# A change to a kernel

A Trainium2 kernel in Tile. Each change is traced through the code before it is run; then its result is given, and at the end why.

## The inputs

From the reference program:

~~~python
D_MODEL = 1024
BATCH = 1
SEQ = 128
DEPTH = 2
DEC_BATCH = 1
DEC_SEQ = 512
PAST_LEN = 128
GRID_W = 64
N_MIXERS = 2
N_POOL_LAYERS = (DEPTH + 1) // 2
N_RET_LAYERS = DEPTH // 2
POOL_WINDOWS = (2, 4, 8, 16)
POOL_GROUPS = 4
POOL_GC = D_MODEL // POOL_GROUPS
RET_HEADS = 4
RET_DK = D_MODEL // RET_HEADS
RET_DV = 2 * RET_DK
RET_HK = RET_HEADS * RET_DK
RET_HV = RET_HEADS * RET_DV
RET_IN = 2 * RET_HK + 2 * RET_HV
RET_CHUNK = 128
D_FF = 4 * D_MODEL
ROPE_BASE = 10000.0
NORM_EPS = 1e-6
GN_EPS = 1e-5
N_MOD = 6
kernel_name = "hybrid_pool_retention_diffusion_step"
_drawn_inputs = setup_inputs
def setup_inputs(seed: int = 0) -> dict:
    key = jax.random.key(seed)
    ks = jax.random.split(key, 20)
    f32 = jnp.float32
    nrm = lambda k, s: jax.random.normal(k, s, f32)
    return {
        "x_prompt": nrm(ks[0], (BATCH, SEQ, D_MODEL)),
        "x_sample": nrm(ks[1], (DEC_BATCH, DEC_SEQ, D_MODEL)),
        "state_ret": 0.5 * nrm(ks[2], (DEC_BATCH, N_RET_LAYERS, 2, RET_HEADS, RET_DK, RET_DV)),
        "c": nrm(ks[3], (DEC_BATCH, D_MODEL)),
        "c_ctx": nrm(ks[4], (D_MODEL,)),
        "w_ada": 0.5 * D_MODEL ** -0.5 * nrm(ks[5], (DEPTH, D_MODEL, N_MOD * D_MODEL)),
        "b_ada": 0.01 * nrm(ks[6], (DEPTH, N_MOD * D_MODEL)),
        "norm_mix_w": 1.0 + 0.05 * nrm(ks[7], (DEPTH, D_MODEL)),
        "norm_mlp_w": 1.0 + 0.05 * nrm(ks[8], (DEPTH, D_MODEL)),
        "pool_w": POOL_GC ** -0.5 * nrm(ks[9], (N_POOL_LAYERS, POOL_GROUPS, POOL_GC, POOL_GC)),
        "pool_b": 0.01 * nrm(ks[10], (N_POOL_LAYERS, POOL_GROUPS, POOL_GC)),
        "pool_scale": 1.0 + 0.1 * nrm(ks[11], (N_POOL_LAYERS, D_MODEL)),
        "ret_w_in": D_MODEL ** -0.5 * nrm(ks[12], (N_RET_LAYERS, D_MODEL, RET_IN)),
        "ret_decay": 5.0 + jnp.arange(RET_HEADS, dtype=f32)[None, None, :]
                     + 0.1 * nrm(ks[13], (N_RET_LAYERS, 2, RET_HEADS)),
        "ret_gn_w": 1.0 + 0.05 * nrm(ks[14], (N_RET_LAYERS, RET_HEADS, RET_DV)),
        "ret_w_out": RET_HV ** -0.5 * nrm(ks[15], (N_RET_LAYERS, RET_HV, D_MODEL)),
        "mlp_w1": D_MODEL ** -0.5 * nrm(ks[16], (DEPTH, D_MODEL, D_FF)),
        "mlp_w2": D_FF ** -0.5 * nrm(ks[17], (DEPTH, D_FF, D_MODEL)),
        "final_norm_w": 1.0 + 0.05 * nrm(ks[18], (D_MODEL,)),
    }
def setup_inputs(seed=0):
    import zlib
    import numpy as np
    out = dict(_drawn_inputs(seed))
    spreads = {}
    factors = {'pool_b': 6.821, 'ret_gn_w': 6.481}
    for name, (base, spread) in spreads.items():
        noise = np.random.default_rng([zlib.crc32(name.encode()), seed]).standard_normal(out[name].shape)
        drawn = base * np.exp(spread * noise) if base else spread * noise
        out[name] = __import__('jax').numpy.asarray(drawn.astype(out[name].dtype))
    for name, factor in factors.items():
        out[name] = (out[name] * factor).astype(out[name].dtype)
    return out
~~~

## The kernel

This version passes the check below. Parts that the changes do not touch are left out, as marked.

~~~python
from contextlib import ExitStack
import numpy as np
import concourse.bass as bass
import concourse.tile as tile
from concourse import mybir
from concourse._compat import with_exitstack
F32 = mybir.dt.float32
F32R = mybir.dt.float32r
I16 = mybir.dt.int16
I32 = mybir.dt.int32
AF = mybir.ActivationFunctionType
ALU = mybir.AluOpType
AX = mybir.AxisListType
PSUM = bass.MemoryType.PSUM
D = 1024
KD = D // 128
SEQ = 128
LAT = 512
GRID_W = 64
ROWS = LAT // GRID_W
DFF = 4096
HEADS = 4
DK = 256
DV = 512
WINDOWS = (2, 4, 8, 16)
NORM_EPS = 1e-6
GN_EPS = 1e-5
TOK = LAT + SEQ
HALF = TOK // 2
HALVES = (slice(0, HALF), slice(HALF, TOK))
PARTS = (((0, slice(0, HALF)),), ((0, slice(0, LAT - HALF)), (1, slice(LAT - HALF, HALF))))
C_ID = 0
C_ROPE = 128
C_N = C_ROPE + 4 * (ROWS + GRID_W)
W_C = 4 * SEQ
W_R = W_C + 4 * GRID_W
SPAN = 2 * ROWS - 2
W_N = W_R + 4 * SPAN
MODES = ("pppp ppvv", "vvgv vgvv", "vvpv vpvg", "vgvg gpvg", "vgpv vpvg")
MODE5 = "s s"
PLAN = ("a2 l a4 w0 a2 w1 v a3 w2 a4 d0 a4 w3 d1 w4 a3 d2 w5 d3 a3 w6 a1 d4 w7 a3 d5 a3 d6 a1 d7",
        "", "a2", "a2", "a2", "a1", "", "", "")
LAG = 1
FIRST = "x x x x x"
LATE = (False, True)
TURN = 5
BACK = 5
OTHER = (0, 4)
AHEAD = 1
FREE = 5
FAST = ((1, 2, 3), (1, 2, 3))
STEPS = (((0, 0, 0, 0, 3, 2, 3, 0), (0, 1, 0, 1, 0, 0, 0, 0)),
         ((), (0, 1, 0, 1, 0, 1, 0, 0)),
         ((), (0, 1, 0, 1, 0, 1, 0, 0)),
         ((), ()))
def constants():
    half, quarter = DK // 2, DK // 4
    freqs = np.float32(10000.0) ** (-np.arange(quarter, dtype=np.float32) / np.float32(quarter))
    freqs = freqs.astype(np.float32)
    tab = np.zeros((128, C_N), np.float32)
    tab[:, C_ID:C_ID + 128] = np.eye(128, dtype=np.float32)
    col = C_ROPE
    for scale in (1.0, DK ** -0.5):
        for n in (ROWS, GRID_W):
            ang = np.arange(n, dtype=np.float32)[None, :] * freqs[:, None]
            c, s = np.cos(ang), np.sin(ang)
            tab[:, col:col + n] = np.concatenate([c, c], 0) * scale
            tab[:, col + n:col + 2 * n] = np.concatenate([-s, s], 0) * scale
            col += 2 * n
    def window(n, w):
        t = np.arange(n)
        lo, hi = np.clip(t - w // 2, 0, n), np.clip(t - w // 2 + w, 0, n)
        return ((t[:, None] >= lo[None, :]) & (t[:, None] < hi[None, :])).astype(np.float32)
    win = np.zeros((128, W_N), np.float32)
    inv = np.zeros((4, TOK), np.float32)
    for g, w in enumerate(WINDOWS):
        p, c, r = window(SEQ, w), window(GRID_W, w), window(ROWS, w)
        win[:, g * SEQ:(g + 1) * SEQ] = p
        win[:, W_C + g * GRID_W:W_C + (g + 1) * GRID_W] = np.concatenate([c, c], 0)
        dist = np.arange(-SPAN // 2 + 1, SPAN // 2 + 1)
        for e in range(2):
            win[64 * e:64 * e + 64, W_R + g * SPAN:W_R + (g + 1) * SPAN] = (
                (e >= dist - w // 2) & (e < dist - w // 2 + w)).astype(np.float32)
        inv[g, :LAT] = (1.0 / (r.sum(0)[:, None] * c.sum(0)[None, :])).reshape(-1)
        inv[g, LAT:] = 1.0 / p.sum(0)
    return tab, win, inv
@with_exitstack
def hybrid_kernel(ctx: ExitStack, tc: tile.TileContext, x_prompt, x_sample, state_ret, c, c_ctx, w_ada, b_ada,
                  norm_mix_w, norm_mlp_w, pool_w, pool_b, pool_scale, ret_w_in, ret_decay, ret_gn_w, ret_w_out,
                  mlp_w1, mlp_w2, final_norm_w, tab, win, inv, y_prompt, y_sample, new_state):
    nc = tc.nc
    V, S, G, T = nc.vector, nc.scalar, nc.gpsimd, nc.tensor
    uid = [0]
    def nm(s):
        uid[0] += 1
        return f"{s}_{uid[0]}"
    const = ctx.enter_context(tc.tile_pool(name="const", bufs=1))
    xp = ctx.enter_context(tc.tile_pool(name="xp", bufs=1))
    hp = ctx.enter_context(tc.tile_pool(name="hp", bufs=1))
    wst = ctx.enter_context(tc.tile_pool(name="wst", bufs=2))
    wsp = ctx.enter_context(tc.tile_pool(name="wsp", bufs=4))
    tmp = ctx.enter_context(tc.tile_pool(name="tmp", bufs=1))
    psum = ctx.enter_context(tc.tile_pool(name="psum", bufs=8, space=PSUM))
    def bank():
        return psum.tile([128, 512], F32, tag="ps", name=nm("ps"))
    def th():
        return t5()[:, 0:HALF]
    def t5():
        return tmp.tile([128, 512], F32, tag="t", name=nm("t"), bufs=7)
    def split(src, hi, lo, sub=V):
        S.copy(hi, src)
        sub.tensor_tensor(lo, src, hi.bitcast(F32), ALU.subtract)
        return hi, lo
    def rsqrt(y, v, t):
        V.tensor_scalar(y.bitcast(I32), v.bitcast(I32), 1, None, ALU.logical_shift_right)
        V.tensor_scalar(y.bitcast(I32), y.bitcast(I32), -1.0, float(0x5f3759df), ALU.mult, ALU.add)
        V.tensor_tensor(t, y, y, ALU.mult)
        V.tensor_tensor(t, t, v, ALU.mult)
        V.scalar_tensor_tensor(t, t, -10.0 / 3.0, t, ALU.add, ALU.mult)
        V.scalar_tensor_tensor(y, t, 5.0, y, ALU.add, ALU.mult)
        V.tensor_tensor(t, y, y, ALU.mult)
        V.scalar_tensor_tensor(t, t, -0.5 * 0.375 ** 3, v, ALU.mult, ALU.mult)
        V.scalar_tensor_tensor(y, t, 1.5 * 0.375, y, ALU.add, ALU.mult)
    extra = []
    def load(src, shape, st=None):
        if not st:
            pool, n = extra[0] if extra else (wst, 2)
            if extra:
                extra.append(extra.pop(0))
            st = pool.tile([128, 2048], F32, tag="wst", name=nm("wst"), bufs=n)
        st = st.rearrange("p (a b) -> p a b", a=shape[0])
        nc.sync.dma_start(out=st, in_=src.rearrange("(k p) n -> p k n", p=128))
        return st
    def split_w(src, sub=V, pool=wsp):
        k, n = src.shape[1:]
        if pool is wsp:
            hi, lo = (pool.tile([128, 1024], F32R, tag=e, name=nm(e), bufs=4) for e in ("whi", "wlo"))
        else:
            both = pool.tile([128, 2048], F32, tag="both", name=nm("both"), bufs=4).bitcast(F32R)
            hi, lo = both[:, 0:1024], both[:, 1024:2048]
        hi, lo = (z.rearrange("p (k n) -> p k n", k=k) for z in (hi, lo))
        return split(src, hi, lo, sub)
    def weights(src, pools=(wsp,), other=0):
        k = src.shape[0] // 128
        wide = 1024 // k
        raw, parts = {}, {}
        def get(j):
            i = j * 128 // wide
            if i not in parts:
                if i // 2 not in raw:
                    raw[i // 2] = load(src[:, i // 2 * 2 * wide:(i // 2 + 1) * 2 * wide], (k, 2 * wide))
                parts[i] = split_w(raw[i // 2][:, :, i % 2 * wide:(i % 2 + 1) * wide], sub=G if i < other else V,
                                   pool=pools[i % len(pools)])
            o = j * 128 % wide
            return [z[:, :, o:o + 128] for z in parts[i]]
        return get
    def mm3(out, w, a, first, last, more=False):
        (wh, wl), (ah, al) = w, a
        T.matmul(out, wh, ah, start=first, stop=False, skip_group_check=more)
        T.matmul(out, wh, al, start=False, stop=False, skip_group_check=more)
        T.matmul(out, wl, ah, start=False, stop=last, skip_group_check=more)
    def gemm(ws, act, h, mid=None):
        out = [bank()[:, 0:HALF] for _ in ws]
        for k in range(len(act)):
            if mid and k == len(act) // 2:
                mid()
            for o, w in zip(out, ws):
                mm3(o, [z[:, k] for z in w], [z[:, HALVES[h]] for z in act[k]], k == 0, k == len(act) - 1)
        return out
    toks = [x_sample[0, 128 * i:128 * i + 128, :] for i in range(4)] + [x_prompt[0]]
    first = tc.tile_pool(name="first", bufs=1)
    fp0 = first.__enter__()
    rc = fp0.tile([16, 128], F32, name="rc")
    nc.scalar.dma_start(out=rc[0:8], in_=c.rearrange("a (n p) -> (a n) p", p=128))
    nc.gpsimd.dma_start(out=rc[8:16], in_=c_ctx.rearrange("(n p) -> n p", p=128))
    tab_sb = const.tile([128, C_N], F32, name="tab_sb")
    nc.scalar.dma_start(out=tab_sb[:, 0:C_ROPE], in_=tab[:, 0:C_ROPE])
    ident = tab_sb[:, C_ID:C_ID + 128]
    ones_d = const.tile([128, 128], F32, name="ones_d")
    V.memset(ones_d, 1.0 / D)
    ones_v = const.tile([128, 128], F32, name="ones_v")
    V.memset(ones_v, 1.0 / DV)
    pc = bank()
    T.transpose(pc[:, 0:16], rc, ident[0:16, 0:16])
    cs = fp0.tile([128, KD, 2], F32, name="cs")
    S.activation(cs, pc[:, 0:16].rearrange("p (c k) -> p k c", c=2), AF.Silu)
    c4 = const.tile([128, KD, 4], F32, name="c4")
    V.memset(c4, 0.0)
    V.tensor_copy(c4[:, :, 0:2], cs)
    chl = const.tile([128, KD, 4], F32R, name="chl")
    V.tensor_copy(chl[:, :, 0:2], cs)
    V.tensor_tensor(chl[:, :, 2:4], cs, chl[:, :, 0:2].bitcast(F32), ALU.subtract)
    vec = const.tile([128, 168], F32, name="vec")
    O_MIX, O_MLP, O_PB, O_PS, O_FN, O_GN, O_B = 0, 16, 32, 40, 48, 56, 72
    def vectors():
        r0 = fp0.tile([72, 128], F32, name="r0")
        r1 = fp0.tile([96, 128], F32, name="r1")
        for o, src in ((O_MIX, norm_mix_w), (O_MLP, norm_mlp_w), (O_PB, pool_b), (O_PS, pool_scale),
                       (O_FN, final_norm_w), (O_GN, ret_gn_w)):
            names = " ".join("abc"[:len(src.shape)])
            flat = src.rearrange(f"{names} -> ({names})") if len(src.shape) > 1 else src
            n = flat.shape[0] // 128
            nc.scalar.dma_start(out=r0[o:o + n, :], in_=flat.rearrange("(n p) -> n p", p=128))
        nc.scalar.dma_start(out=r1, in_=b_ada.rearrange("l (n p) -> (l n) p", p=128))
        pv = bank()
        T.transpose(pv[:, 0:72], r0, ident[0:72, 0:72])
        T.transpose(pv[:, 72:168], r1, ident[0:96, 0:96])
        V.tensor_copy(vec, pv[:, 0:168])
    mod = [[const.tile([128, KD, 2], F32, name=f"mod{i}_{m}") for m in range(6)] for i in range(2)]
    ready = set()
    room = [None, None]
    def ada(works, lag):
        queue, late = [], []
        def products(pa, w, lhs, kk, first, last):
            for k in range(2):
                for j, z in enumerate(w):
                    T.matmul(pa, lhs[:, kk + k, :], z[:, k, :], start=first and k == 0 and j == 0,
                             stop=last and k == 1 and j == len(w) - 1)
            if last:
                row = t5()[0:4]
                S.copy(row, pa)
                return row
        def turn(i, m, q, row):
            pt = bank()
            for k in range(4):
                T.transpose(pt[:, k * 4:k * 4 + 4], row[:, k * 128:(k + 1) * 128], ident[0:4, 0:4])
            V.tensor_reduce(mod[i][m][:, q * 4:q * 4 + 4, :], pt[:, 0:16].rearrange("p (n s c) -> p n c s", s=2, c=2),
                            axis=AX.X, op=ALU.add)
            done(i, m)
        def done(i, m):
            if (i, m) not in half:
                half.add((i, m))
                return
            ob = O_B + i * 48 + m * KD
            bias = vec[:, ob:ob + KD].unsqueeze(2).to_broadcast([128, KD, 2])
            V.tensor_tensor(mod[i][m], mod[i][m], bias, ALU.add)
            ready.add((i, m))
        def sums(acc, w, kk):
            for k in range(2):
                for j in range(2):
                    by = c4[:, kk + k, j:j + 1]
                    if kk + k == 0:
                        V.tensor_scalar(acc[:, j], w[:, k], by, None, ALU.mult)
                    else:
                        V.scalar_tensor_tensor(acc[:, j], w[:, k], by, acc[:, j], ALU.mult, ALU.add)
        def turn_sums(i, m, q, acc):
            for j in range(2):
                pt = bank()
                for k in range(4):
                    T.transpose(pt[:, k * 128:(k + 1) * 128], acc[:, j, k * 128:(k + 1) * 128], ident)
                V.tensor_reduce(mod[i][m][:, q * 4:q * 4 + 4, j], pt.rearrange("p (n k) -> p n k", n=4), axis=AX.X,
                                op=ALU.add)
            done(i, m)
        def issue():
            place, args = queue.pop(0)
            row = products(*args)
            if late:
                turn(*late.pop())
            if row is not None:
                late.append((*place, row))
        def load_all():
            for i, m, _ in works:
                for q in range(2):
                    for p in range(0, 4, 2):
                        col = m * D + q * 512
                        yield load(w_ada[i, p * 256:p * 256 + 512, col:col + 512], (4, 512), room[0] and room[0]())
        half, loads, pieces = set(), [], load_all()
        for i, m, modes in works:
            for q, modes_q in enumerate(modes.split()):
                if modes_q == "s":
                    acc = room[1]()[:, 0:1024].rearrange("p (j n) -> p j n", j=2)
                else:
                    pa = bank()[0:4, :]
                for p in range(4):
# ... lines 275 to 279 left out
                    if modes_q == "s":
                        sums(acc, w, 2 * p)
                        if queue:
                            issue()
# ... lines 284 to 286 left out
                        if p == 3:
                            turn_sums(i, m, q, acc)
                        continue
                    mode = modes_q[p]
# ... lines 291 to 297 left out
        if late:
            turn(*late.pop())
    def ada_sums(works, place):
        for i, m in works:
            for q in range(4):
                col = m * D + q * 256
                w = load(w_ada[i, :, col:col + 256], (8, 256))
                acc = place()
                for k in range(KD):
                    for j in range(2):
                        by = c4[:, k, j:j + 1]
                        if k == 0:
                            V.tensor_scalar(acc[j], w[:, k], by, None, ALU.mult)
                        else:
                            V.scalar_tensor_tensor(acc[j], w[:, k], by, acc[j], ALU.mult, ALU.add)
                yield
                pt = bank()
                for j in range(2):
                    for k in range(2):
                        T.transpose(pt[:, (2 * j + k) * 128:(2 * j + k + 1) * 128], acc[j][:, k * 128:(k + 1) * 128], ident)
                V.tensor_reduce(mod[i][m][:, q * 2:q * 2 + 2, :], pt.rearrange("p (j n k) -> p n j k", j=2, n=2),
                                axis=AX.X, op=ALU.add)
            ob = O_B + i * 48 + m * KD
            V.tensor_tensor(mod[i][m], mod[i][m], vec[:, ob:ob + KD].unsqueeze(2).to_broadcast([128, KD, 2]), ALU.add)
            ready.add((i, m))
    def stepper(gen):
        def step(n=1, until=None):
            while n if until is None else until not in ready:
                try:
                    next(gen)
                except StopIteration:
                    return
                n -= 1
        return step
    def scale_of(i, m, o):
        a = const.tile([128, KD, 2], F32, name=nm("a"))
        V.scalar_tensor_tensor(a, mod[i][m], 1.0, vec[:, o:o + KD].unsqueeze(2).to_broadcast([128, KD, 2]),
                               ALU.add, ALU.mult)
        return a
    xall = xp.tile([128, KD, TOK], F32, name="xall")
    xT = [xall[:, d, :] for d in range(KD)]
    class Squares:
        def __init__(self, ones, eps, late=False):
            self.acc, self.ones, self.n, self.eps = None, ones, 0, eps
            self.late = [] if late else None
            self.v = self.r = None
        def add(self, *ts):
            first = self.n == 0
            sq = tmp.tile([128, HALF], F32, tag="sqacc", name=nm("sqacc"), bufs=2) if first else th()
# ... lines 347 to 355 left out
            elif first:
                self.acc = sq
            elif self.n == 1:
                V.scalar_tensor_tensor(self.acc, sq, self.eps, self.acc, ALU.add, ALU.add)
            else:
                V.tensor_tensor(self.acc, self.acc, sq, ALU.add)
            self.n += 1
        def total(self, left):
            while len(self.late) > left:
                start = self.v is None
                if start:
                    self.v = bank()[:, 0:HALF]
                T.matmul(self.v, self.ones, self.late.pop(0), start=start, stop=left == 0 and not self.late)
        def rstd(self):
# ... lines 370 to 373 left out
            else:
                self.v = bank()[:, 0:HALF]
                T.matmul(self.v, self.ones, self.acc, start=True, stop=True)
            t = th()
            y = tmp.tile([128, HALF], F32, tag="rstd", name=nm("rstd"), bufs=2)
# ... lines 379 to 381 left out
    def h_tiles(d, dt=F32R):
        return [hp.tile([128, TOK], dt, tag=f"h{d}{e}", name=nm(f"h{d}{e}")) for e in "hl"]
    def norm_tile(h, d, r, a, sh, tiles):
        t = th()
        hi, lo = (z[:, HALVES[h]] for z in tiles[d])
        if len(PARTS[h]) > 1:
            f = th()
            V.tensor_tensor(t, xT[d][:, HALVES[h]], r, ALU.mult)
            for j, cols in PARTS[h]:
                S.activation(f[:, cols], t[:, cols], AF.Identity, scale=a[:, d, j:j + 1], bias=sh[:, d, j:j + 1])
            S.copy(hi, f)
            return lambda: V.tensor_tensor(lo, f, hi.bitcast(F32), ALU.subtract)
        for j, cols in PARTS[h]:
            V.scalar_tensor_tensor(t[:, cols], xT[d][:, HALVES[h]][:, cols], a[:, d, j:j + 1], r[:, cols],
                                   ALU.mult, ALU.mult)
            S.activation(hi[:, cols], t[:, cols], AF.Identity, bias=sh[:, d, j:j + 1])
        def low():
            for j, cols in PARTS[h]:
                V.scalar_tensor_tensor(lo[:, cols], t[:, cols], sh[:, d, j:j + 1], hi[:, cols].bitcast(F32),
                                       ALU.add, ALU.subtract)
        return low
    def add_to_x(d, h, ps, gate):
        for j, cols in PARTS[h]:
            x = xT[d][:, HALVES[h]][:, cols]
            V.scalar_tensor_tensor(x, ps[:, cols], gate[:, d, j:j + 1], x, ALU.mult, ALU.add)
    def tail(product, gate, along):
        sqs = [Squares(ones_d, NORM_EPS * D / 128) for _ in range(2)]
        for h in range(2):
            for n in range(KD):
                ps = product(n, h)
                if h == 1:
                    along(n, sqs[0])
                add_to_x(n, h, ps, gate)
                sqs[h].add(xT[n][:, HALVES[h]])
        along(KD, sqs[0])
        return sqs[1]
    def normed(norm):
        r, splits = [], []
        def along(n, sq):
            if n == 0:
                r.append(sq.rstd())
                return
            splits.append(norm(0, n - 1, r[0]))
            for part in splits[:-1] if n < KD else splits:
                part()
            del splits[:-1]
        return along
    def follow(sq, norm, items):
        r = []
        def products(item, h, mid=None):
            return gemm([w() for w in item[0]], item[1], h, mid)
        out = products(items[0], 0, lambda: r.append(sq.rstd()))
        splits = []
        for d in range(KD):
            splits.append(norm(1, d, r[0]))
            if d:
                splits[d - 1]()
        splits[-1]()
        items[0][2](0, out)
        for h in range(2):
            for item in items[1 - h:]:
                item[2](h, products(item, h))
    with tc.tile_pool(name="pool", bufs=1) as pp:
        extra[:] = [(wst, 2), (pp, 3), (pp, 3), (wst, 2), (pp, 3)]
        win_sb = pp.tile([128, W_N], F32, name="win_sb")
        room[1] = lambda: pp.tile([128, 1024], F32, tag="acc", name=nm("acc"), bufs=1)
        astep = stepper(ada([(0, m, modes) for m, modes in zip((1, 0, 2, 4, 3), MODES)], LAG))
        ss = pp.tile([128, 8], F32, name="ss")
        rs = pp.tile([128, 8], F32, name="rs")
        r2 = pp.tile([128, 8], F32, name="r2")
        xt = []
        for word in FIRST.split():
            if word[0] == "a":
                astep(int(word[1:]))
            else:
                i = len(xt)
                xt.append(pp.tile([128, D], F32, name=f"xt{i}"))
                nc.sync.dma_start(out=xt[i], in_=toks[i])
        for i in range(5):
            junk = wsp.tile([128, D], F32R, tag="whi", name=nm("junk"))
            S.activation(junk, xt[i], AF.Square, accum_out=ss[:, i:i + 1])
        def turned(i, copy):
            for b in range(2):
                ps = bank()
                for d in range(4):
                    o = (b * 4 + d) * 128
                    T.transpose(ps[:, d * 128:(d + 1) * 128], xt[i][:, o:o + 128], ident)
                copy(xall[:, b * 4:b * 4 + 4, i * 128:i * 128 + 128], ps.rearrange("p (d t) -> p d t", d=4))
# ... lines 470 to 481 left out
        def group(g):
            iv = pp.tile([128, TOK], F32, tag="iv", name=nm("iv"), bufs=2)
            nc.scalar.dma_start(out=iv, in_=inv[g:g + 1, :].to_broadcast([128, TOK]))
            pm = pp.tile([128, SPAN, GRID_W], F32R, tag="pm", name=nm("pm"), bufs=2)
            r = win_sb[:, W_R + g * SPAN:W_R + (g + 1) * SPAN]
            cw = win_sb[:, W_C + g * GRID_W:W_C + (g + 1) * GRID_W]
            G.tensor_tensor(pm, r.unsqueeze(2).to_broadcast([128, SPAN, GRID_W]),
                            cw.unsqueeze(1).to_broadcast([128, SPAN, GRID_W]), ALU.mult)
            xh, xl = ([t5().rearrange("p (i n) -> p i n", i=2).bitcast(F32R) for _ in range(2)] for _ in range(2))
            for i in range(4):
                split(xt[i][:, g * 256:(g + 1) * 256], xh[i // 2][:, i % 2], xl[i // 2][:, i % 2])
            return iv, pm, xh, xl
# ... lines 494 to 520 left out
        def scaled_diff(d):
            if not a0:
                astep(until=(0, 0))
                a0.append(scale_of(0, 1, O_MIX))
            t = pp.tile([128, TOK], F32, tag="df", name=nm("df"), bufs=2)
# ... lines 526 to 536 left out
        def load_tables():
            nc.sync.dma_start(out=win_sb, in_=win)
            nc.sync.dma_start(out=tab_sb[:, C_ROPE:], in_=tab[:, C_ROPE:])
        def run(plan):
            for word in plan.split():
                {"w": pooled, "d": scaled_diff, "a": astep, "v": vectors, "l": load_tables}[word[0]](*map(int, word[1:]))
        run(PLAN[0])
        astep(until=(0, 2))
        ga = pp.tile([128, KD, 2], F32, name="ga0")
        gb = pp.tile([128, KD, 2], F32, name="gb0")
# ... lines 547 to 553 left out
        pst = wst.tile([128, 2048], F32, tag="wst", name=nm("wst")).rearrange("p (g k n) -> p g k n", g=4, k=2)
        nc.sync.dma_start(out=pst, in_=pool_w[0].rearrange("g (k p) n -> p g k n", p=128))
        for g in range(0, 4, 2):
            hi, lo = (wsp.tile([128, 1024], F32R, tag=e, name=nm(e)).rearrange("p (g k n) -> p g k n", g=2, k=2)
# ... lines 558 to 560 left out
        def pool_get(n):
            return [z[:, n // 2 % 2, :, n % 2 * 128:n % 2 * 128 + 128] for z in pw[n // 4]]
        h0 = []
        def pool_add(n, h):
            add_to_x(n, h, gemm([pool_get(n)], diff[n // 2 * 2:n // 2 * 2 + 2], h)[0], ga)
        sqs = [Squares(ones_d, NORM_EPS * D / 128, late) for late in LATE]
        for h in range(2):
# ... lines 568 to 575 left out
            sqs[h].add(xT[KD - 1][:, HALVES[h]])
        astep(until=(0, 3))
        h0 = [scale_of(0, 4, O_MLP), mod[0][3], [h_tiles(d) for d in range(KD)]]
        norm0 = lambda h, d, r: norm_tile(h, d, r, *h0)
        splits = [norm0(0, 0, r0)]
        for d in range(1, KD):
# ... lines 582 to 588 left out
    def decays():
        dec = th()[:, 0:8]
        y, s, s2, lg, ll, nlg = (const.tile([128, 8], F32, name=f"lg{k}") for k in range(6))
# ... lines 592 to 609 left out
        zeta = const.tile([128, 8], F32, name="zeta")
        npos = const.tile([128, 896], I16, name="npos")
        G.iota(npos, [[1, 896]], base=-384, channel_multiplier=-1)
        ipos = const.tile([128, 2, 512], I16, name="ipos")
        G.iota(ipos[:, 0, :], [[1, 512]], base=1, channel_multiplier=0)
        G.iota(ipos[:, 1, :], [[-1, 512]], base=512, channel_multiplier=0)
        ppos = const.tile([128, 2], F32, name="ppos")
# ... lines 617 to 624 left out
    def mlp(i, sq, norm, hm, step, along):
        with tc.tile_pool(name=f"hid{i}", bufs=1) as hid:
            room[:] = [None, lambda: hid.tile([128, 2048], F32, tag="both", name=nm("both"), bufs=4)]
            blocks = [slice(b * 1024, (b + 1) * 1024) for b in range(4)]
            gets = []
            for cols in blocks:
                gets.append(weights(mlp_w1[i, :, cols], other=OTHER[i] if cols is blocks[0] else 0))
                gets.append(weights(mlp_w2[i, cols], (wsp, hid) if cols is blocks[3] else (wsp,)))
            def get(b, n):
                for o in range(1, AHEAD + 1):
                    if b * 8 + n + o < 64 and not ((b * 8 + n + o) // 16 in FAST[i] and (b * 8 + n + o) // 8 % 2 == 0):
                        gets[(b * 8 + n + o) // 8]((n + o) % 8)
                return gets[b](n)
            def quarters():
                both = [hid.tile([128, 2048], F32, tag="both", name=nm("tq"), bufs=4).bitcast(F32R) for _ in range(4)]
                place = lambda q, t: [both[q][:, (2 * t + e) * HALF:(2 * t + e + 1) * HALF] for e in range(2)]
                part = lambda d, h: [z[:, HALVES[h]] for z in hm[d]]
                for q in range(4):
                    b11, b12, b21, b22 = (th() for _ in range(4))
# ... lines 644 to 657 left out
            def seven(src):
                (a11, a12), (a21, a22) = ([st[:, 4 * e:4 * e + 4] for e in range(2)] for st in (
                    load(src[:, o:o + 256], (8, 256)) for o in (0, 256)))
                def parts():
                    return [wsp.tile([128, 1024], dt, tag=e, name=nm(e), bufs=4).rearrange("p (k n) -> p k n", k=4)
                            for e, dt in (("whi", F32R), ("wlo", F32R))]
# ... lines 664 to 709 left out
            for b in range(4):
                act = [[hid.tile([128, TOK], F32R, tag=f"a{n}{e}", name=nm("a")) for e in "hl"] for n in range(8)]
                def hidden(n, h, ps):
                    r, f = th(), th()
                    S.activation(r, ps, AF.Relu)
                    S.activation(f, r, AF.Square)
                    split(f, *[z[:, HALVES[h]] for z in act[n]])
                def pair(n):
                    def take(h, out):
                        for j, ps in enumerate(out):
                            hidden(n + j, h, ps)
                    return [lambda j=j: get(0, n + j) for j in range(2)], hm, take
                if b == 0:
                    follow(sq, norm, [pair(0), pair(2)])
# ... lines 724 to 739 left out
                if i == 0 and b == 0:
                    step(until=(0, 5))
                if b == 3:
                    room[:] = [None, None]
                    return tail(lambda n, h: gemm([get(7, n)], act, h)[0], mod[i][5], along)
                for n in range(KD):
                    for h in range(2):
                        add_to_x(n, h, gemm([get(2 * b + 1, n)], act, h)[0], mod[i][5])
                    step(STEPS[b][1][n])
    def modulations():
        yield from ada([(0, 5, MODE5)], 0)
        yield from ada_sums([(1, 1), (1, 0)], lambda: [tmp.tile([128, HALF], F32, tag="sqacc", name=nm("acc"),
                                                                bufs=2)[:, 0:256] for _ in range(2)])
    step0 = stepper(modulations())
    h1 = []
    def norm1(h, d, r):
        if not h1:
            step0(until=(1, 0))
            h1.extend([scale_of(1, 1, O_MIX + KD), mod[1][0], [h_tiles(d) for d in range(KD)]])
        return norm_tile(h, d, r, *h1)
    sq = mlp(0, sq, norm0, h0[2], step0, normed(norm1))
    h1t = h1[2]
    with tc.tile_pool(name="ret", bufs=1) as rp:
        def r5():
            return rp.tile([128, 512], F32R, tag="r5", name=nm("r5"), bufs=6)
        lg, nlg, npos, ipos, zeta = tables
        def slots(n, width):
            return [rp.tile([128, TOK], F32R, tag=f"A{n + e}", name=nm("A"))[:, 0:width] for e in range(2)]
        def queries_keys(hd):
            rot, prm = {}, {}
            gets = {}
            for nmq, c0 in (("q", hd * DK), ("k", 1024 + hd * DK)):
                gets[nmq] = weights(ret_w_in[0, :, c0:c0 + 256])
                for t in range(2):
                    parts = slots(4 * (nmq == "k") + 2 * t, LAT)
                    t1 = rp.tile([128, LAT], F32, tag=f"q{t}", name=nm("q")) if nmq == "q" else None
                    prm[nmq, t] = rp.tile([128, SEQ], F32, tag=f"p{nmq}{t}", name=nm("pr"))
                    rot[nmq, t] = (t1, parts)
            def take(nmq, t, h, ps):
                ct = C_ROPE if nmq == "q" else C_ROPE + 144
                t1, parts = rot[nmq, t]
                n = (HALF, LAT - HALF)[h]
                cols = slice(HALF * h, HALF * h + n)
                sw = th()[:, 0:n]
                t1 = th()[:, 0:n] if t1 is None else t1[:, cols]
                S.copy(sw[0:64], ps[64:128, 0:n])
                S.copy(sw[64:128], ps[0:64, 0:n])
                if h == 1:
                    S.activation(prm[nmq, t], ps[:, n:HALF], AF.Copy, scale=1.0 if nmq == "q" else DK ** -0.5)
                rw = slice(HALF // GRID_W * h, HALF // GRID_W * h + n // GRID_W)
                shape = [128, n // GRID_W, GRID_W]
                if t == 0:
                    cb, sb = (tab_sb[:, ct + o:ct + o + 8][:, rw].unsqueeze(2).to_broadcast(shape) for o in (0, 8))
                else:
                    cb, sb = (tab_sb[:, ct + o:ct + o + 64].unsqueeze(1).to_broadcast(shape) for o in (16, 80))
                grid = lambda z: z.rearrange("p (r q) -> p r q", q=GRID_W)
                V.tensor_tensor(grid(t1), grid(ps[:, 0:n]), cb, ALU.mult)
                V.tensor_tensor(grid(sw), grid(sw), sb, ALU.mult)
                V.tensor_tensor(t1, t1, sw, ALU.add)
                split(t1, *[z[:, cols] for z in parts])
            def pair(nmq):
                def take2(h, out):
                    for t, ps in enumerate(out):
                        take(nmq, t, h, ps)
                return [lambda t=t: gets[nmq](t) for t in range(2)], h1t, take2
            def single(nmq, t):
                for h in range(2):
                    take(nmq, t, h, gemm([gets[nmq](t)], h1t, h)[0])
            return (rot, prm), [pair("q"), pair("k")], [(lambda u=u: single(*u)) for u in
                                                         ((nmq, t) for nmq in "qk" for t in range(2))]
        def mean_of(src):
            m = rp.tile([128, 1], F32, tag="cm", name=nm("cm"), bufs=4)
            V.tensor_reduce(m, src, axis=AX.X, op=ALU.add)
            V.tensor_scalar(m, m, -1.0 / DV, None, ALU.mult)
            return m
        def centre(src, hi, lo):
            m = mean_of(src)
            S.activation(hi, src, AF.Identity, bias=m)
            V.scalar_tensor_tensor(lo, src, m, hi.bitcast(F32), ALU.add, ALU.subtract)
            return hi, lo
        def values(hd):
            out = [bank() for _ in range(5)]
            c0 = 2048 + hd * DV
            for e in range(2):
                st = load(ret_w_in[0, e * 512:(e + 1) * 512, c0:c0 + 512], (4, 512))
                for f in range(2):
                    w = split_w(st[:, 2 * f:2 * f + 2])
                    for i in range(5):
                        for k in range(2):
                            hh = [z[:, i * 128:i * 128 + 128] for z in h1t[e * 4 + f * 2 + k]]
                            first, last = e == 0 and f == 0 and k == 0, e == 1 and f == 1 and k == 1
                            T.matmul(out[i], hh[0], w[0][:, k, :], start=first, stop=False)
                            T.matmul(out[i], hh[1], w[0][:, k, :], start=False, stop=False)
                            T.matmul(out[i], hh[0], w[1][:, k, :], start=False, stop=last)
            vs = [centre(out[i], *[rp.tile([128, DV], F32R, tag=f"v{i}{e}", name=nm("v")) for e in "hl"])
                  for i in range(4)]
            vpr = t5()
            vpc = rp.tile([128, DV], F32, tag="vpc", name=nm("vpc"))
            S.copy(vpr, out[4])
            V.tensor_scalar(vpc, vpr, mean_of(vpr), None, ALU.add)
            return vs, split(vpr, t5().bitcast(F32R), t5().bitcast(F32R)), vpc
        def states(hd, prm, vpr):
            pk = bank()
            for t in range(2):
                T.transpose(pk[:, t * 128:(t + 1) * 128], prm["k", t], ident)
            kz = []
            for rr in range(2):
                both = t5().bitcast(F32R)
                hi, lo = both[:, 0:256], both[:, 256:512]
                z = zeta[:, 4 * rr + hd:4 * rr + hd + 1]
                S.activation(hi, pk[:, 0:256], AF.Copy, scale=z)
                V.scalar_tensor_tensor(lo, pk[:, 0:256], z, hi.bitcast(F32), ALU.mult, ALU.subtract)
                kz.append((hi, lo))
            yield
            for rr in range(2):
                for t in range(2):
                    pst = bank()
                    mm3(pst, [z[:, t * 128:(t + 1) * 128] for z in kz[rr]], vpr, True, True)
                    so = t5()
                    S.copy(so, pst)
                    nc.gpsimd.dma_start(out=new_state[0, 0, rr, hd, t * 128:(t + 1) * 128, :], in_=so)
                yield
        def gates(hd):
            get = weights(ret_w_in[0, :, 4096 + hd * DV:4096 + (hd + 1) * DV])
            def one(e, mid=None, between=None):
                sg = rp.tile([128, TOK], F32, tag=f"sg{e}", name=nm("sg"))
                for h in range(2):
                    S.activation(sg[:, HALVES[h]], gemm([get(e)], h1t, h, mid if h == 0 else None)[0], AF.Silu)
                    if between:
                        next(between, None)
                return sg
            return one
        def attention(hd, rot, prm, vs, vpc):
            lf, lb, nlb = lg[:, hd:hd + 1], lg[:, 4 + hd:5 + hd], nlg[:, 4 + hd:5 + hd]
            xi = [rp.tile([128, TOK], F32, tag=f"sg{3 - r}", name=nm("xi"))[:, 0:LAT] for r in range(2)]
            for r in range(2):
                S.activation(xi[r], ipos[:, r, :], AF.Exp, scale=(lf, lb)[r])
            dm = rp.tile([128, 896], F32, tag="dm", name=nm("dm"))
            V.tensor_scalar(dm, npos, 0.0, lf, ALU.max, ALU.mult)
            for cols in (slice(0, 448), slice(448, 896)):
                t = t5()[:, 0:448]
                V.tensor_scalar(t, npos[:, cols], 0.0, nlb, ALU.min, ALU.mult)
                V.tensor_tensor(dm[:, cols], dm[:, cols], t, ALU.add)
            S.activation(dm, dm, AF.Exp)
            def state_operands(r, t):
                st = t5()
                nc.sync.dma_start(out=st, in_=state_ret[0, 0, r, hd, t * 128:(t + 1) * 128, :])
                sh_, sl_ = centre(st, r5(), r5())
                qx = t5()
                V.tensor_tensor(qx, rot["q", t][0], xi[r], ALU.mult)
                return sh_, sl_, split(qx, r5(), r5())
            first = state_operands(0, 0)
            return lambda: attend(hd, rot, prm, vs, vpc, dm, state_operands, first)
        def attend(hd, rot, prm, vs, vpc, dm, state_operands, first):
            osl = [bank() for _ in range(4)]
            def from_state(r, t):
                sh_, sl_, q = first if r == t == 0 else state_operands(r, t)
                for e in range(4):
                    cols = slice(e * 128, (e + 1) * 128)
                    mm3(osl[e], (sh_[:, cols], sl_[:, cols]), q, r == t == 0, r == t == 1)
            for t in range(2):
                from_state(0, t)
            def scores(jt):
                sp = bank()
                for t in range(2):
                    kh, kl = (z[:, jt * 128:jt * 128 + 128] for z in rot["k", t][1])
                    mm3(sp, (kh, kl), rot["q", t][1], t == 0, t == 1)
                sc_ = t5()
                V.tensor_tensor(sc_, sp, dm[:, 384 - 128 * jt:896 - 128 * jt], ALU.mult)
                return split(sc_, r5(), r5())
            def outputs(jt, sc_):
                for e in range(4):
                    cols = slice(e * 128, (e + 1) * 128)
                    mm3(osl[e], (vs[jt][0][:, cols], vs[jt][1][:, cols]), sc_, False, False)
            ready = [scores(0)]
            for jt in range(1, 4):
                ready.append(scores(jt))
                outputs(jt - 1, ready[jt - 1])
            outputs(3, ready[3])
            for t in range(2):
                from_state(1, t)
            pp_ = bank()
            for t in range(2):
                T.matmul(pp_[:, 0:128], prm["k", t], prm["q", t], start=(t == 0), stop=(t == 1))
            scp = rp.tile([128, 128], F32, tag="scp", name=nm("scp"))
            V.tensor_tensor(scp, pp_[:, 0:128], dm[:, 384:512], ALU.mult)
            po = bank()
            for e in range(4):
                T.matmul(po[:, e * 128:(e + 1) * 128], vpc[:, e * 128:(e + 1) * 128], scp, start=True, stop=True)
            return osl, po
        def gated(hd, gate, sg, osl, po):
            sqs = [Squares(ones_v, GN_EPS * DV / 128), Squares(ones_v, GN_EPS * DV / 128)]
            pe = [po[:, e * 128:(e + 1) * 128] for e in range(4)]
            for e in range(4):
                sqs[0].add(osl[e][:, 0:HALF])
                sqs[1].add(osl[e][:, HALF:LAT], pe[e])
            r = []
            sg.append(gate(2, lambda: r.extend([sq.rstd() for sq in sqs])))
            us = [slots(2 * e, TOK) for e in range(4)]
            for e in range(4):
                if e == 2:
                    sg.append(gate(3))
                w = vec[:, O_GN + hd * 4 + e:O_GN + hd * 4 + e + 1]
                V.scalar_tensor_tensor(sg[e][:, 0:LAT], osl[e], w, sg[e][:, 0:LAT], ALU.mult, ALU.mult)
                V.scalar_tensor_tensor(sg[e][:, LAT:TOK], pe[e], w, sg[e][:, LAT:TOK], ALU.mult, ALU.mult)
                for h in range(2):
                    u = th()
                    V.tensor_tensor(u, sg[e][:, HALVES[h]], r[h], ALU.mult)
                    split(u, *[z[:, HALVES[h]] for z in us[e]])
            return us
        qk, pairs, _ = queries_keys(0)
        follow(sq, norm1, pairs)
        vv = values(0)
        h2 = []
        def norm2(h, d, r):
            if not h2:
                h2.extend([scale_of(1, 4, O_MLP + KD), mod[1][3], [h_tiles(d) for d in range(KD)]])
            return norm_tile(h, d, r, *h2)
        step1 = stepper(ada_sums([(1, 2), (1, 4), (1, 3), (1, 5)], lambda: [rp.tile(
            [128, 256], F32, tag=f"acc{j}", name=nm("acc")) for j in range(2)]))
        for hd in range(HEADS):
            gate = gates(hd)
            final = states(hd, qk[1], vv[1])
            next(final)
            attn = attention(hd, *qk, vv[0], vv[2])
            step1()
            sg = [gate(0, between=final)]
            step1()
            sg.append(gate(1, between=final))
            step1()
            us = gated(hd, gate, sg, *attn())
            step1()
            get = weights(ret_w_out[0, hd * DV:(hd + 1) * DV])
            if hd < HEADS - 1:
                vv = values(hd + 1)
                if hd == 0:
                    step1(until=(1, 2))
                for n in range(KD):
                    for h in range(2):
                        add_to_x(n, h, gemm([get(n)], us, h)[0], mod[1][2])
                qk, _, singles = queries_keys(hd + 1)
                for u in singles:
                    u()
            else:
                sq = tail(lambda n, h: gemm([get(n)], us, h)[0], mod[1][2], normed(norm2))
    def finish():
        wb = [hp.tile([128, TOK], F32, tag=f"h0{e}", name=nm("wb"))[:, 0:512] for e in "hl"]
        for b in range(2):
            nc.sync.dma_start(out=wb[b], in_=final_norm_w[b * 512:(b + 1) * 512].unsqueeze(0).to_broadcast([128, 512]))
        starts = ((0, 128, 192), (320, 384, 512))
        outs = ((y_sample[0, 0:128], y_sample[0, 128:256], y_sample[0, 256:320]),
                (y_sample[0, 320:448], y_sample[0, 448:512], y_prompt[0]))
        r = {}
        def rstd(h, sq):
            v = bank()[:, 0:3]
            for j, o in enumerate(starts[h]):
                T.matmul(v[:, j:j + 1], sq.acc[:, o - h * HALF:o - h * HALF + 128], ones_d[:, 0:1], start=True, stop=True)
            y, t = (const.tile([128, 3], F32, name=nm("r")) for _ in range(2))
            rsqrt(y, v, t)
            r[h] = y
        def out(h, j):
            o = starts[h][j]
            for b in range(2):
                ps = bank()
                for d in range(4):
                    T.transpose(ps[:, d * 128:(d + 1) * 128], xT[b * 4 + d][:, o:o + 128], ident)
                y = hp.tile([128, TOK], F32, tag=f"h{1 + 3 * h + j}{'hl'[b]}", name=nm("y"))[:, 0:512]
                V.scalar_tensor_tensor(y, ps, r[h][:, j:j + 1], wb[b], ALU.mult, ALU.mult)
                rows = outs[h][j]
                (nc.sync, nc.scalar)[b].dma_start(out=rows[:, b * 512:(b + 1) * 512], in_=y[128 - rows.shape[0]:128])
        return rstd, out
    final = []
    def along(n, sq):
        if n == 0:
            final.extend(finish())
            final[0](0, sq)
        elif n % 2 == 0 and n < KD:
            final[1](0, n // 2 - 1)
    sq = mlp(1, sq, norm2, h2[2], lambda n=1, until=None: None, along)
    final[0](1, sq)
    for j in range(3):
        final[1](1, j)
_INS = ['x_prompt', 'x_sample', 'state_ret', 'c', 'c_ctx', 'w_ada', 'b_ada', 'norm_mix_w', 'norm_mlp_w', 'pool_w',
        'pool_b', 'pool_scale', 'ret_w_in', 'ret_decay', 'ret_gn_w', 'ret_w_out', 'mlp_w1', 'mlp_w2', 'final_norm_w']
_OUTS = [((1, SEQ, D), 'float32'), ((1, LAT, D), 'float32'), ((1, 1, 2, HEADS, DK, DV), 'float32')]
def kernel(**inputs):
    import concourse.bacc as _bacc
    from concourse.bass_utils import run_bass_kernel_spmd as _run
    nc = _bacc.Bacc("TRN2", target_bir_lowering=False, num_devices=1)
    arrays, args = {}, []
    tab, win, inv = constants()
    given = [(name, inputs[name]) for name in _INS] + [("tab", tab), ("win", win), ("inv", inv)]
    for name, a in given:
        a = np.ascontiguousarray(a)
        arrays[f"in_{name}_dram"] = a
        args.append(nc.dram_tensor(f"in_{name}_dram", a.shape, mybir.dt.from_np(a.dtype), kind="ExternalInput").ap())
    for i, (shape, dtype) in enumerate(_OUTS):
        dt = mybir.dt.from_np(np.dtype(dtype))
        args.append(nc.dram_tensor(f"out_{i}_dram", shape, dt, kind="ExternalOutput").ap())
    with tile.TileContext(nc) as tc:
        hybrid_kernel(tc, *args)
    r = _run(nc, [arrays], core_ids=[0])
    return tuple(r.results[0][f"out_{i}_dram"] for i in range(len(_OUTS)))
~~~

## The check

Each version is built for the chip and then run in the instruction-level simulator with its race detector on. The run must end, and the outputs must be finite and agree with the reference within bounds. A version can fail by a data race, a semaphore race, a deadlock, NaN or inf, wrong values, a read of memory that it has not written, or a refusal by the build. The simulator fills memory that was never written with NaN and refuses most reads of bytes that still belong to an earlier tile. Tile gives a tile its slot at its first write; tiles of one tag take their slots in the order in which the code first writes them, while other ready work may be reordered; a deadlock over slots is found when the kernel is built.

## Change 1, to the kernel above

~~~diff
--- before.py
+++ after.py
@@ -45,7 +45,7 @@
 LATE = (False, True)
 TURN = 5
 BACK = 5
-OTHER = (0, 4)
+OTHER = (0, 0)
 AHEAD = 1
 FREE = 5
 FAST = ((1, 2, 3), (1, 2, 3))
@@ -949,14 +949,15 @@
             return us
         qk, pairs, _ = queries_keys(0)
         follow(sq, norm1, pairs)
+        step1 = stepper(ada_sums([(1, 2), (1, 4), (1, 3), (1, 5)], lambda: [rp.tile(
+            [128, 256], F32, tag=f"acc{j}", name=nm("acc")) for j in range(2)]))
+        step1()
         vv = values(0)
         h2 = []
         def norm2(h, d, r):
             if not h2:
                 h2.extend([scale_of(1, 4, O_MLP + KD), mod[1][3], [h_tiles(d) for d in range(KD)]])
             return norm_tile(h, d, r, *h2)
-        step1 = stepper(ada_sums([(1, 2), (1, 4), (1, 3), (1, 5)], lambda: [rp.tile(
-            [128, 256], F32, tag=f"acc{j}", name=nm("acc")) for j in range(2)]))
         for hd in range(HEADS):
             gate = gates(hd)
             final = states(hd, qk[1], vv[1])
@@ -964,7 +965,8 @@
             attn = attention(hd, *qk, vv[0], vv[2])
             step1()
             sg = [gate(0, between=final)]
-            step1()
+            if hd == 0:
+                step1()
             sg.append(gate(1, between=final))
             step1()
             us = gated(hd, gate, sg, *attn())
@@ -972,8 +974,7 @@
             get = weights(ret_w_out[0, hd * DV:(hd + 1) * DV])
             if hd < HEADS - 1:
                 vv = values(hd + 1)
-                if hd == 0:
-                    step1(until=(1, 2))
+                step1()
                 for n in range(KD):
                     for h in range(2):
                         add_to_x(n, h, gemm([get(n)], us, h)[0], mod[1][2])
~~~

### Trace

1. The diff, hunk by hunk.
 - `OTHER = (0, 4)` becomes `(0, 0)`: the engine of the `lo` subtract for parts 0..3 of `mlp_w1[1]` block 0; tag `wlo`.
 - `step1` is created earlier, and one `step1()` runs before `values(0)`; tags `wst`, `acc0`, `acc1`.
 - The step between `gate(0)` and `gate(1)` runs for head 0 only.
 - `step1(until=(1, 2))`, head 0 only, becomes a plain `step1()` in heads 0..2, between `values(hd + 1)` and the `add_to_x` loop.

2. `OTHER`. `weights` passes `sub=G if i < other else V`; with other = 0 all eight parts use `V.tensor_tensor(lo, src, hi.bitcast(F32), ALU.subtract)`. Sources are fp32 SBUF and the output is SBUF, all starting at partition 0. Parts 4..7 already use exactly this form, so the operands are legal. The Trainium skill's Vector engine page warns of two SBUF inputs that start in different quadrants; here both start in quadrant 0, so that hazard does not arise.

3. Could the move put a Vector subtract in front of work that frees its own `wlo` slot? `wsp` has four slots per tag. Parts 0..3 of MLP 1 take the slots of the four `ret_w_out` parts of head 3 (k = 4, wide = 256). Those are last read in `tail`, h = 1: part 0 by n = 1, part 3 by n = 7. The Vector operations feeding those matmuls (`gated`) and draining their banks (`add_to_x`) are written earlier in the code than `follow`. None needs an MLP part. In `follow`, `get(0, 3)` prefetches part 4, whose slot is part 0's and whose release comes in the h = 1 products. That part was on Vector before as well (4 is not < 4), and those products read only cached parts and `hm`. The slot order of the tags is unchanged. No cycle is seen; the interior of the omitted `fast` path is not printed, and block 0 does not take it by `FAST`.

4. How many resumptions does the generator need? `ada_sums` yields once per (work, q), 16 times for four works. Resumption n transposes the acc of n−1 and then fills a new one. The bias add and `ready.add` of a work occur on resumptions 5, 9, 13 and 17, the last one ending in StopIteration, which `step` catches.

5. New count by hand.
 - Before `values(0)`: 1.
 - Head 0: after attention 2, after gate(0) 3, after gate(1) 4, after `gated` 5, after `values(1)` 6.
 - Head 1: 7, 8, 9, then 10 after `values(2)`.
 - Head 2: 11, 12, 13, then 14.
 - Head 3: 15, 16, 17; the `else` branch has no step.
 The total is 17, as needed.

6. Are the readers served in time? `mod[1][2]` is completed on resumption 5; head 0 reads it in `add_to_x` after resumption 6. Dropping `until` loses nothing, since five have gone by. `mod[1][4]` is done on 9 and `mod[1][3]` on 13, while `norm2` reads them in head 3's tail. `mod[1][5]` is completed on 17, after `gated` of head 3; its reader is `mlp(1, ...)`, later. All q halves and the bias are written by then.

7. Does the first early step use anything not yet made? It calls `load(w_ada...)`, reads `c4` (written at the start) and writes `acc0`/`acc1` through `rp`, which is open. At k = 0 `V.tensor_scalar(acc[j], ...)` overwrites, so no stale byte is accumulated. The pool keeps the same tags and sizes.

8. Could `acc` with one slot, or `wst` with two, stall for good? Each resumption reads the old acc with `T.transpose` before writing the new, so the release precedes the request. For `wst`, the longest-held tile is the raw one of `gates`: loaded at gate(0), last split at gate(1). One step load fits between them in head 0, none in heads 1..3. The early load is consumed by its own sums. In heads 1 and 2 the new step follows `values`, whose loads are all split already, and `ret_w_out` is lazy and not loaded until the loop.

9. Banks at the new place: `osl` and `po` were consumed in `gated`; the five `values` banks are drained by `centre` or by `S.copy`. One `pt` bank then follows, written by four transposes of 128 columns, exactly 512, and no accumulation shares it. The `final` generator is advanced by the `between` calls and is independent of the dropped step.

10. Weighing: the riskiest new access is the read of `mod[1][2]` in head 0 without `until`, closed by the fifth resumption after `gated`; next is `mod[1][5]`, closed exactly on the 17th. No fault was found in the printed lines, so a pass is forecast.

Verdict before the run: it passes the check (chance of passing: 95 in 100).

### Result

The version passed the check. It also gave the right result on a Trainium2 chip.

## Why change 1 passed

A near version read memory that it had not written, or went out of bounds:

~~~text
RuntimeError: Attempt to read data for sbuf tensor mod1_5_110 (id: 25) accessed memory that's uninitialized
~~~

From that version to this one:

~~~diff
--- before.py
+++ after.py
@@ -950,4 +950,7 @@
         qk, pairs, _ = queries_keys(0)
         follow(sq, norm1, pairs)
+        step1 = stepper(ada_sums([(1, 2), (1, 4), (1, 3), (1, 5)], lambda: [rp.tile(
+            [128, 256], F32, tag=f"acc{j}", name=nm("acc")) for j in range(2)]))
+        step1()
         vv = values(0)
         h2 = []
@@ -956,6 +959,4 @@
                 h2.extend([scale_of(1, 4, O_MLP + KD), mod[1][3], [h_tiles(d) for d in range(KD)]])
             return norm_tile(h, d, r, *h2)
-        step1 = stepper(ada_sums([(1, 2), (1, 4), (1, 3), (1, 5)], lambda: [rp.tile(
-            [128, 256], F32, tag=f"acc{j}", name=nm("acc")) for j in range(2)]))
         for hd in range(HEADS):
             gate = gates(hd)
@@ -974,8 +975,5 @@
             if hd < HEADS - 1:
                 vv = values(hd + 1)
-                if hd == 0:
-                    step1(until=(1, 2))
-                else:
-                    step1()
+                step1()
                 for n in range(KD):
                     for h in range(2):
~~~

The place most easily broken is the number of resumptions of the `step1` generator. `ada_sums` yields once per quarter, 16 times for four works; the last `V.tensor_reduce` and the bias add of `(1, 5)` run only on resumption 17. The changed version makes 1 before `values(0)`, then 5, 4, 4 and 3 in the four heads: exactly 17.

The near version has neither the early `step1()` nor a replacement for it. Its head 0 makes 4 plain steps and one more through `until=(1, 2)`, since that work ends on resumption 5. Heads 1 and 2 make 4 each and head 3 makes 3: 16. The generator stops at its sixteenth yield, so columns 6 and 7 of `mod[1][5]` are never written and its bias add never runs. `add_to_x` in `mlp(1, ...)` reads them as `gate[:, d, j:j + 1]`; the message names `mod1_5`, though not the instruction, so that reader is likely.

The added `step1()` before `values(0)` and the plain step in place of `until` supply the missing resumption together: with the early step, five resumptions precede that line, so `until=(1, 2)` kept there would have made none and the count would have stayed at 16. The deciding rule comes from the code's own generator and from the message on uninitialized memory. In the starting kernel the count was 5, 4, 4, 4, also 17.

The trace in hindsight. The forecast was right. Steps 4 and 5 decided it: 17 resumptions are needed and 1 + 5 + 4 + 4 + 3 are made, which the code confirms. Step 6 placed the completion of `mod[1][5]` on resumption 17 and step 10 called it "closed exactly on the 17th"; it is the very tile that the near version left unfinished.

The result settles the doubts over `wlo` slots, `wst` and the banks at the new place for this build and run. The remark in step 3 on the `fast` path rests partly on lines left out, though `FAST` excludes block 0 in the printed constants.

To carry over. When calls that advance a generator are moved, made conditional or swapped for a plain step, count the resumptions to the last one, including the code after the final yield, and check that each result is finished before its first reader.
